# A change to a kernel

A Trainium2 kernel in Tile. Each change is traced through the code before it is run; then its result is given, and at the end why.

## The inputs

From the reference program:

~~~python
D_MODEL = 1024
BATCH = 1
SEQ = 256
DEPTH = 2
N_MIXERS = 2
HEAD_DIM = 128
GDN_HEADS = D_MODEL // HEAD_DIM
GDN_CONV = 4
GDN_CHUNK = 64
NSA_Q_HEADS = D_MODEL // HEAD_DIM
NSA_KV_HEADS = NSA_Q_HEADS // 4
CMP_LEN = 32
CMP_STRIDE = 16
SLC_BLOCK = 64
SLC_TOPK = 16
WINDOW = 512
NSA_Q_BLOCK = 64
MEM_TOKENS = 256
MEM_HEADS = 4
NUM_BUCKETS = 32
MAX_DISTANCE = 128
D_FF = ((8 * D_MODEL // 3 + 255) // 256) * 256
FFN_CONV = 3
MEM_WIDTH = MEM_HEADS * HEAD_DIM
MIX_WIDTH = D_MODEL + MEM_WIDTH
GDN_COLS = 4 * GDN_HEADS * HEAD_DIM + 2 * GDN_HEADS
NSA_KV_WIDTH = NSA_KV_HEADS * HEAD_DIM
NSA_COLS = NSA_Q_HEADS * HEAD_DIM + 6 * NSA_KV_WIDTH + 3 * NSA_Q_HEADS
N_GDN = (DEPTH + 1) // 2
N_NSA = DEPTH // 2
EPS = 1e-6
GRID_W = 64
CTX_LEN = 256
HEAD_DIM_2 = 64
ATTN_WIDTH = D_MODEL // 2
N_Q_HEADS = ATTN_WIDTH // HEAD_DIM_2
N_KV_HEADS = 2
Q_GROUP = N_Q_HEADS // N_KV_HEADS
KV_WIDTH = N_KV_HEADS * HEAD_DIM_2
ATTN_SCALE = HEAD_DIM_2 ** -0.5
Q_BLOCK = 128
N_MOD = 9
def setup_inputs(seed=0):
    out = dict(first_inputs(seed))
    for name, value in second_inputs(seed + 1).items():
        if name != "x":
            out[name + "_2"] = value
    return out
def setup_inputs(seed=0):
    import zlib
    import numpy as np
    out = dict(_drawn_inputs(seed))
    spreads = {}
    factors = {'norm_mix_w': 3.047,
     'norm_ffn_w': 2.767,
     'mem_norm_w': 8.0,
     'gdn_norm_w': 4.857,
     'nsa_cmp_pos_k': 8.0,
     'nsa_cmp_pos_v': 10.825,
     'ffn_conv_b': 4.04,
     'ctx_2': 5.216,
     'b_mod_2': 3.765,
     'qk_norm_g_2': 8.0,
     'pool_scale_2': 5.241,
     'v_norm_g_2': 5.536,
     'b_sp_2': 5.444,
     'rel_bias': 2.908}
    for name, (base, spread) in spreads.items():
        noise = np.random.default_rng([zlib.crc32(name.encode()), seed]).standard_normal(out[name].shape)
        drawn = base * np.exp(spread * noise) if base else spread * noise
        out[name] = __import__('jax').numpy.asarray(drawn.astype(out[name].dtype))
    for name, factor in factors.items():
        out[name] = (out[name] * factor).astype(out[name].dtype)
    return out
~~~

## The kernel

This version passes the check below. Parts that the changes do not touch are left out, as marked.

~~~python
import math
from contextlib import ExitStack
import numpy as np
import concourse.bass as bass
import concourse.tile as tile
from concourse import mybir
from concourse._compat import with_exitstack
F32 = mybir.dt.float32
F32R = mybir.dt.float32r
BF16 = mybir.dt.bfloat16
AF = mybir.ActivationFunctionType
OP = mybir.AluOpType
AX = mybir.AxisListType
P = 128
D = 1024
S = 256
KD = D // P
DFF = 2816
# ... lines 19 to 25 stand in the diff
    i = np.arange(P)
# ... lines 27 to 36 stand in the diff
    ang = np.stack([(t // 64).astype(np.float32)[:, None] * inv, (t % 64).astype(np.float32)[:, None] * inv], 1)
    co, si = np.cos(ang).astype(np.float32), np.sin(ang).astype(np.float32)
    cc = np.stack([co, co], 2).reshape(S, 64)
    ss = np.stack([-si, si], 2).reshape(S, 64)
    rope = np.stack([cc, ss], 1).reshape(2, P, 2 * 64)
    c[:, C_ROPE:C_ROPE + 256] = rope.transpose(1, 0, 2).reshape(P, 256)
    pool = np.zeros((S, 4, S), np.float32)
    for g, w in enumerate((2, 4, 8, 16)):
        lo, hi = np.clip(t - w // 2, 0, S), np.clip(t + w // 2, 0, S)
        a = ((t[:, None] >= lo[None, :]) & (t[:, None] < hi[None, :])) / (hi - lo).astype(np.float32)[None, :]
        pool[:, g] = a - np.eye(S)
    c[:, C_POOL:] = pool.reshape(2, P, 4 * S).transpose(1, 0, 2).reshape(P, 2048)
    d = 255 - np.arange(512)
    n = np.maximum(d, 0)
    logv = np.log(np.maximum(n, 1).astype(np.float32) / 16) / math.log(128 / 16)
    large = np.minimum(16 + (logv * 16).astype(np.int32), 31)
    b = np.where(n < 16, n, large)
# ... lines 54 to 57 left out
def bc(ap, dim, n):
    return ap.unsqueeze(dim).to_broadcast([*ap.shape[:dim], n, *ap.shape[dim:]])
def view(ap, shape):
    names = "abcd"[:len(shape)]
    return ap.rearrange(f"p ({' '.join(names)}) -> p {' '.join(names)}", **dict(zip(names[1:], shape[1:])))
def interleave(gens, width):
    gens, live = list(gens), []
    while gens or live:
        while gens and len(live) < width:
            live.append(gens.pop(0))
# ... lines 68 to 70 left out
def play(gens):
    for g in gens:
        next(g, None)
def pipeline(items, first, second, ahead):
    done = []
    for i in range(len(items) + ahead):
        if i < len(items):
            done.append(first(*items[i]))
        if i >= ahead:
            second(*items[i - ahead], done[i - ahead])
class Cols:
# ... lines 82 to 87 left out
    def k(self, k, sl=slice(None)):
# ... lines 89 to 94 left out
    def start(self):
        if self.w is None:
            self.w = self.load()
        return self.w
class Net:
    def __init__(self, ctx, tc, a, out):
        self.ctx, self.tc, self.nc, self.a, self.out = ctx, tc, tc.nc, a, out
        pool = lambda name, **k: ctx.enter_context(tc.tile_pool(name=name, **k))
        self.cst = pool("cst", bufs=1)
        self.wp = pool("wp", bufs=3)
        self.pg = pool("pg", bufs=20)
        self.scp = pool("scp", bufs=8)
        self.sm = pool("sm", bufs=4)
        self.mp = pool("mp", bufs=2)
        self.ps = pool("ps", bufs=8, space=bass.MemoryType.PSUM)
# ... lines 110 to 112 left out
    def page(self, name, shape=(1024,), dt=F32):
        self.n += 1
        t = self.pg.tile([P, 1024], dt, tag="pg", name=f"{name}{self.n}")
        n = int(np.prod(shape))
        return t[:, :n] if len(shape) == 1 else view(t[:, :n], shape)
    def sc(self, dt=F32):
        self.n += 1
        return self.scp.tile([P, 512], dt, tag="sc", name=f"sc{self.n}")
    def small(self, tag, n, bufs=None):
        self.n += 1
        return self.sm.tile([P, n], F32, tag=tag, name=f"{tag}{self.n}", bufs=bufs)
    def bank(self, tag="ps"):
        self.n += 1
        return self.ps.tile([P, 512], F32, tag=tag, bufs=7 if tag == "ps" else 1, name=f"{tag}{self.n}")
# ... lines 127 to 129 left out
    def first_constants(self):
        nc = self.nc
        self.c3 = self.cst.tile([P, 384], F32, name="c3")
        nc.sync.dma_start(self.c3[:, 0:128], self.a["cst"][:, 0:128])
        self.ident = self.c3[:, 0:128]
        self.triu = self.c3[:, 128:256]
        self.flip = self.c3[:, 256:384]
        self.mhalf = self.cst.tile([P, 16], F32, name="mhalf")
        nc.vector.memset(self.mhalf, -0.5)
        self.phalf = self.cst.tile([P, 4], F32, name="phalf")
        nc.vector.memset(self.phalf, 0.5)
        self.vec = self.cst.tile([P, 512], F32, name="vec")
        self.vcol = {}
        self.vectors([("norm_mix_w", 16)], 3 * P + 88)
    def vectors(self, group, c0):
        nc, a = self.nc, self.a
        t = self.sc()[:, 0:P]
        r = 0
        for name, n in group:
            if name[-1] in "01" and name.startswith("ffn_conv"):
                src = a[name[:-1]][int(name[-1])]
            else:
                src = a[name]
            nc.sync.dma_start(t[r:r + n], src.flatten().rearrange("(r c) -> r c", c=P))
            self.vcol[name] = c0 + r
            r += n
        ps = self.bank()
        self.tr(ps[:, :r], t[:r], self.ident[:r, :r])
        nc.vector.tensor_copy(self.vec[:, c0:c0 + r], ps[:, :r])
    def constants(self):
        nc = self.nc
        nc.sync.dma_start(self.c3[:, 128:384], self.a["cst"][:, 128:384])
        self.eye4 = self.cst.tile([P, 32], F32, name="eye4")
        nc.vector.tensor_reduce(self.eye4, self.ident.rearrange("p (j b) -> p b j", j=4), axis=AX.X, op=OP.add)
        self.ones = self.cst.tile([P, 4], F32, name="ones")
# ... lines 165 to 179 left out
    def w(self, src, shape, pages=False):
        self.n += 1
        kk, n = shape
        raw = self.wp.tile([P, 2048], F32, tag="raw", name=f"raw{self.n}")[:, :kk * n]
        rv = view(raw, shape)
        srcs = src if isinstance(src, list) else [src]
# ... lines 186 to 194 left out
        for i in range(2):
            rh = raw[:, i * m:(i + 1) * m]
            self.nc.scalar.activation(hi[i], rh, AF.Copy)
            for j in range(2):
                c = slice(j * m // 2, (j + 1) * m // 2)
                self.nc.vector.tensor_tensor(lo[i][:, c], rh[:, c], hi[i][:, c].bitcast(F32), op=OP.subtract)
        hi, lo = ([y for x in xs for y in ([x[:, k * n:(k + 1) * n] for k in range(kk // 2)])] for xs in (hi, lo))
        return list(zip(hi, lo))
    def wk(self, w, k, sl=slice(None)):
        return w[k][0][:, sl], w[k][1][:, sl]
    def split(self, hi, lo, src):
        self.nc.scalar.activation(hi, src, AF.Copy)
        self.nc.vector.tensor_tensor(lo, src, hi.bitcast(F32), op=OP.subtract)
    def mm(self, *a, **k):
        self.last = self.nc.tensor.matmul(*a, **k).ins
# ... lines 210 to 216 left out
    def steps(self):
        while True:
            self.step()
            yield
    def mm3(self, out, l, r, start, stop):
        mm = self.mm
        mm(out, l[0], r[0], start=start, stop=False)
        mm(out, l[0], r[1], start=False, stop=False)
        mm(out, l[1], r[0], start=False, stop=stop)
    def rstd(self, ss, n, scale, tag):
        r = self.small(tag, n)
        self.nc.vector.tensor_scalar(r, ss, scale, EPS, op0=OP.mult, op1=OP.add)
        self.nc.gpsimd.tensor_tensor(r, r, self.mhalf[:, :n], op=OP.pow)
        return r
    def sumsq(self, x):
        ss = self.small("ss", 2)
        for c in range(2):
            self.nc.scalar.activation(self.sc(BF16), x[:, c * 512:(c + 1) * 512], AF.Square, scale=1.0 / 32,
                                      accum_out=ss[:, c:c + 1])
        return ss
    def sumsq4(self, x, out):
        junk = self.sc()
# ... lines 239 to 246 left out
    def norm_t(self, x, t, outs, ss=None, later=False):
        nc = self.nc
        r = self.row_rstd(self.sumsq(x) if ss is None else ss)
        tok = slice(t * P, (t + 1) * P)
        xn = [self.sc() for _ in range(2)]
        nc.vector.tensor_scalar(xn[0], x[:, :512], r, None, op0=OP.mult)
        nc.scalar.activation(xn[1], x[:, 512:], AF.Copy, scale=r)
        if later:
            outs[0][2].rest.append(lambda: self.norm_cols(xn, tok, outs))
        else:
            self.norm_cols(xn, tok, outs)
    def norm_cols(self, xn, tok, outs):
        nc = self.nc
        for b in range(2):
            ps = view(self.transpose4([xn[b][:, k * P:(k + 1) * P] for k in range(4)]), (4, P))
            for gain, shift, o in outs:
                tmp = view(self.sc(), (4, P))
                for i in range(4):
# ... lines 265 to 268 left out
                    else:
                        nc.scalar.activation(tmp[:, i], ps[:, i], AF.Identity, scale=g, bias=f)
                    if i % 2:
                        j = slice(i - 1, i + 1)
                        self.split(o.hi[b][:, j, tok], o.lo[b][:, j, tok], tmp[:, j])
    def transpose4(self, ins):
        ps = self.bank()
        for i, x in enumerate(ins):
            r, c = x.shape
            self.tr(ps[:c, i * P:i * P + r], x, self.ident[:r, :r])
        return ps
    def wcols(self, src, c0, n, pages=False):
        return self.w(src[:, c0:c0 + n].rearrange("(k p) c -> p k c", p=P), [KD, n], pages)
    def ws(self, w, h, f, out):
        sl = slice(f * P, (f + 1) * P)
        for k in range(KD):
            self.mm3(out, self.wk(w, k, sl), h.k(k), k == 0, k == KD - 1)
    def xs(self, w, h, t, out):
        sl = slice(t * P, (t + 1) * P)
        for k in range(KD):
            self.mm3(out, h.k(k, sl), w[k], k == 0, k == KD - 1)
    def feature_steps(self, src, c0, n, h, consume):
        for g in range(n // 256):
            w = self.wcols(src, c0 + g * 256, 256)
            ps = self.bank()
            for f in range(2):
                self.ws(w, h, f, ps[:, f * S:(f + 1) * S])
                if f:
                    consume(2 * g, ps)
                yield
    def feature_rows(self, *args):
        for _ in self.feature_steps(*args):
            pass
# ... lines 302 to 313 stand in the diff
        for _ in self.token_steps(*args):
            pass
    def tail_rows(self, src, c0, n, h):
        nc = self.nc
        hw = (n + 512) // 2
        banks = [[self.bank() for _ in range(2)] for _ in range(2)]
        for q in range(4):
            w = self.w(src[q * 256:(q + 1) * 256, c0:c0 + 2 * hw].rearrange("(k p) c -> p k c", p=P), [2, 2 * hw])
            for t in range(2):
                for b in range(2):
                    for k in range(2):
                        self.mm3(banks[t][b][:, :hw], h.k(2 * q + k, slice(t * P, (t + 1) * P)),
                                 self.wk(w, k, slice(b * hw, (b + 1) * hw)),
                                 q == 0 and k == 0, q == 3 and k == 1)
        small = view(self.small("tail", 48, 1)[:, :2 * n], (2, n))
        qm = self.page("qm", (4, S))
        for t in range(2):
            nc.vector.tensor_copy(small[:, t], banks[t][0][:, :n])
            row = self.sc()
            nc.scalar.activation(row[:, :hw - n], banks[t][0][:, n:hw], AF.Copy, scale=P ** -0.5)
            nc.scalar.activation(row[:, hw - n:], banks[t][1][:, :hw], AF.Copy, scale=P ** -0.5)
            tp = self.transpose4([row[:, i * P:(i + 1) * P] for i in range(4)])
            nc.scalar.activation(qm[:, :, t * P:(t + 1) * P], view(tp, (4, P)), AF.Copy)
        return small, qm
    def down(self, nk, wsrc, lhs, done, streams=1, ahead=None, between={}):
        acc = {}
        pend = []
        def half(i, w, hs, t, s, c):
            h = hs[s][t]
            for k in range(2):
                cs = slice(c * 512, (c + 1) * 512)
                self.mm3(acc[s, t][c], (h[0][:, k], h[1][:, k]), self.wk(w, k, cs),
                         i == 0 and k == 0, i == nk - 1 and k == 1)
        def run(i, w, hs, t):
            for s in range(streams):
                if i == 0:
                    acc[s, t] = [self.bank("fill" if s and t and c else "ps") for c in range(2)]
                for c in range(2):
                    half(i, w, hs, t, s, c)
        for i in range(nk):
# ... lines 354 to 357 left out
            pend.append((i, w, hs))
# ... lines 359 to 376 left out
    def ffn(self, hs, w_up, w_down, done, conv=None, first=None, ahead=None, between={}):
# ... lines 378 to 381 left out
        if n == 1:
            w = first.start()
            vb = [self.bank() for _ in range(2)]
            for t in range(2):
                ps = self.bank()
# ... lines 387 to 390 left out
                for g in range(2):
                    self.xs(w[g], hs[0], t, ps[:, g * S:(g + 1) * S])
                row = self.sc()
                nc.scalar.activation(row, ps, AF.Copy)
                for g in range(2):
                    for f in range(2):
                        self.tr(vb[g][:, f * S + t * P:f * S + (t + 1) * P],
                                            row[:, (2 * g + f) * P:(2 * g + f + 1) * P], self.ident)
            early = {0: vb[0], 1: vb[1]}
        for g in range(NFC):
# ... lines 401 to 408 left out
            for half, s in order:
# ... lines 410 to 414 left out
                ps = self.bank()
# ... lines 416 to 420 left out
                y = gates[s] = self.sc()
                if conv is None:
                    nc.scalar.activation(y, ps, AF.Silu)
                    continue
                cw, cb = conv
                for f in range(2):
                    tap = lambda j: self.v(cw, j * 22 + 2 * g + f, 1)
                    p_, y_ = ps[:, f * S:(f + 1) * S], y[:, f * S:(f + 1) * S]
                    nc.scalar.activation(y_, p_, AF.Identity, scale=tap(2), bias=self.v(cb, 2 * g + f, 1))
                    for j in (1, 0):
                        d = 2 - j
                        nc.vector.scalar_tensor_tensor(y_[:, d:], p_[:, :S - d], tap(j), y_[:, d:],
                                                       op0=OP.mult, op1=OP.add)
                nc.scalar.activation(y, y, AF.Silu)
# ... lines 435 to 437 left out
        def lhs(s, i):
            hi, lo = self.sc(F32R), self.sc(F32R)
# ... lines 440 to 450 left out
    def mem_kv(self, layer, h):
        nc = self.nc
        km, vm = self.page("km", (4, S)), self.page("vm", (2, 512))
        src = self.a["mem_w_kv"][layer]
        keys = self.feature_steps(src, 0, 512, h,
                                  lambda f0, ps: nc.scalar.activation(km[:, f0:f0 + 2], view(ps, (2, S)), AF.Copy))
        def steps():
            yield from keys
            yield from self.token_steps(src, 512, h, lambda t, ps: nc.scalar.activation(vm[:, t], ps, AF.Copy))
        return (km, vm), steps()
    def mem_attend(self, qm, kv):
        nc = self.nc
        km, vm = kv
        out = [self.page("mo", (2, 4, P), F32R) for _ in range(2)]
        def unit(t, hp):
            ps = self.bank()
            for j in range(2):
                self.mm(ps[:, j * S:(j + 1) * S], qm[:, 2 * hp + j, t * P:(t + 1) * P],
                        km[:, 2 * hp + j], start=True, stop=True)
            p = self.softmax(view(ps, (2, S)))
            yield
            tp = self.transpose4([p[:, j, k * P:(k + 1) * P] for j in range(2) for k in range(2)])
            pt = self.sc()
            nc.scalar.activation(pt, tp, AF.Copy)
            yield
            pv = self.bank()
            for j in range(2):
                for k in range(2):
                    self.mm(pv[:, j * P:(j + 1) * P], vm[:, k, (2 * hp + j) * P:(2 * hp + j + 1) * P],
                            pt[:, (2 * j + k) * P:(2 * j + k + 1) * P], start=k == 0, stop=k == 1)
            self.split(out[t][:, 0, 2 * hp:2 * hp + 2], out[t][:, 1, 2 * hp:2 * hp + 2], view(pv[:, :256], (2, P)))
        return out, [unit(t, hp) for t in range(2) for hp in range(2)]
    def softmax(self, s):
        nc = self.nc
        _, a, n = s.shape
        mx, sm = self.small("mx", 8), self.small("smx", 8)
        nc.vector.tensor_reduce(mx[:, :a], s, axis=AX.X, op=OP.max, negate=True)
        p = view(self.sc(), (a, n))
        for i in range(a):
            nc.scalar.activation(p[:, i], s[:, i], AF.Exp, bias=mx[:, i:i + 1], accum_out=sm[:, i:i + 1])
        nc.vector.reciprocal(sm[:, :a], sm[:, :a])
        for i in range(a):
            nc.vector.tensor_scalar(p[:, i], p[:, i], sm[:, i:i + 1], None, op0=OP.mult)
        return p
    def gdn(self, h, first):
        nc, a = self.nc, self.a
        mm = self.mm
        tt, ts, stt = nc.vector.tensor_tensor, nc.vector.tensor_scalar, nc.vector.scalar_tensor_tensor
        src = a["gdn_w_in"][0]
        G = 4
        v2 = lambda x: view(x, (2, 8))
# ... lines 502 to 511 stand in the diff
        ba, qm = self.tail_rows(src, 4096, 16, h)
        gs = self.small("gs", 256, 1)
        hv, beta, x, e, zz, q2, g, gc, egc, negc, kd, c, nk, aq = (gs[:, i * 16:(i + 1) * 16] for i in range(14))
        for o, name in ((0, "gdn_dt_bias"), (8, "gdn_a_log")):
            nc.sync.dma_start(hv[:, o:o + 8], a[name].to_broadcast([P, 8]))
        nc.scalar.activation(hv[:, 8:16], hv[:, 8:16], AF.Exp)
        nc.scalar.activation(v2(beta), ba[:, :, 0:8], AF.Exp, scale=-1.0)
        ts(beta, beta, 1.0, None, op0=OP.add)
        nc.vector.reciprocal(beta, beta)
        tt(v2(x), ba[:, :, 8:16], bc(hv[:, 0:8], 1, 2), op=OP.add)
        stt(e, x, -1.0, x, op0=OP.mult, op1=OP.max)
        nc.scalar.activation(e, e, AF.Exp, scale=-1.0)
        ts(zz, e, 2.0, None, op0=OP.add)
        nc.vector.reciprocal(zz, zz)
        tt(zz, zz, e, op=OP.mult)
        tt(q2, zz, zz, op=OP.mult)
# ... lines 528 to 533 left out
        stt(v2(g), v2(x), -1.0, bc(hv[:, 8:16], 1, 2), op0=OP.mult, op1=OP.mult)
        def decays():
            ps = self.bank()
            mm(ps[:, 0:16], self.triu, g, start=True, stop=True)
            mm(ps[:, 16:32], self.ones[:, 0:1].to_broadcast([P, P]), g, start=True, stop=True)
            nc.vector.tensor_copy(gc, ps[:, 0:16])
            tt(kd, ps[:, 16:32], gc, op=OP.subtract)
# ... lines 541 to 543 left out
        def conv_steps(j, nm):
            dst = [self.page(nm, (8, P)) for _ in range(2)]
            def conv(f0, ps):
                y = self.sc()
                for f in range(2):
                    tap = lambda i: self.v("gdn_conv_w", i * 24 + j * 8 + f0 + f, 1)
                    p_, y_ = ps[:, f * S:(f + 1) * S], y[:, f * S:(f + 1) * S]
                    nc.scalar.activation(y_, p_, AF.Copy, scale=tap(3))
                    for i in (2, 1, 0):
                        d = 3 - i
                        stt(y_[:, d:], p_[:, :S - d], tap(i), y_[:, d:], op0=OP.mult, op1=OP.add)
                for n in range(2):
                    nc.scalar.activation(dst[n][:, f0:f0 + 2], view(y, (2, S))[:, :, n * P:(n + 1) * P], AF.Silu)
            return dst, self.feature_steps(src, j * D, D, h, conv)
        units = [(n, hg) for n in range(2) for hg in range(2)]
        grp = lambda t, hg: t[:, hg * 512:(hg + 1) * 512]
        LT, AT = {}, {}
        def unit(n, hg):
            heads = range(hg * G, hg * G + G)
            hs = slice(hg * G, hg * G + G)
            u0 = n * 8 + hg * G
            us = slice(u0, u0 + G)
            tk = self.transpose4([kT[n][:, i] for i in heads])
            self.sumsq4(tk, nk[:, us])
            pd = self.transpose4([gc[:, u:u + 1].to_broadcast([P, P]) for u in range(u0, u0 + G)])
            ts(nk[:, us], nk[:, us], EPS, None, op0=OP.add)
            nc.vector.reciprocal(c[:, us], nk[:, us])
            tt(c[:, us], c[:, us], beta[:, us], op=OP.mult)
            nc.gpsimd.tensor_tensor(nk[:, us], nk[:, us], self.phalf, op=OP.pow)
            if n == 0:
                tt(kd[:, us], kd[:, us], c[:, us], op=OP.mult)
            dec = self.sc()
            for i, (d_, p_) in enumerate(zip(four(dec), four(pd))):
                ts(d_, p_, gc[:, u0 + i:u0 + i + 1], 0.0, op0=OP.subtract, op1=OP.min)
            nc.scalar.activation(dec, dec, AF.Exp)
            for i, d_ in enumerate(four(dec)):
                stt(d_, d_, c[:, u0 + i:u0 + i + 1], self.triu, op0=OP.mult, op1=OP.mult)
            yield
            for dst, nm, other in ((LT, "LT", kT), (AT, "AT", qT)):
                if n not in dst:
                    dst[n] = self.page(nm)
                ps = self.bank()
                for i, p_ in zip(heads, four(ps)):
                    mm(p_, kT[n][:, i], other[n][:, i], start=True, stop=True)
                tt(grp(dst[n], hg), ps, dec, op=OP.mult)
            if n == 0:
                tt(kT[n][:, hs], blk(tk), bc(kd[:, us], 2, P), op=OP.mult)
            yield
            tq = self.transpose4([qT[n][:, i] for i in heads])
            self.sumsq4(tq, aq[:, us])
            ts(aq[:, us], aq[:, us], float(P), P * EPS, op0=OP.mult, op1=OP.add)
            nc.gpsimd.tensor_tensor(aq[:, us], aq[:, us], self.mhalf[:, :G], op=OP.pow)
# ... lines 596 to 601 stand in the diff
        play([ks] * 4)
        decays()
        qT, qs = conv_steps(0, "q")
        play([qs] * 3)
        hm.rest.pop(0)()
        play([qs] * 3)
        hm.finish()
# ... lines 609 to 665 stand in the diff
        def chunk(n):
            ys = {}
            if n:
                for hg, heads in hgs:
                    ps = self.bank()
                    for i, p_, s_ in zip(heads, four(ps), four(state[hg])):
                        mm(p_, kT[n][:, i], s_, start=True, stop=True)
                    for i, p_, r_ in zip(heads, four(ps), four(grp(NKV[n], hg))):
                        stt(r_, p_, negc[:, n * 8 + i:n * 8 + i + 1], r_, op0=OP.mult, op1=OP.add)
                yield
            for hg, heads in hgs:
                py = self.bank()
                for p_, l_, r_ in zip(four(py), four(grp(U[n], hg)), four(grp(NKV[n], hg))):
                    mm(p_, l_, r_, start=True, stop=True)
                y = ys[hg] = self.sc()
                nc.scalar.activation(y, py, AF.Copy)
            yield
            for hg, heads in hgs:
                if not n:
                    ps = self.bank()
                    for p_, l_, r_ in zip(four(ps), four(grp(KD_, hg)), four(ys[hg])):
                        mm(p_, l_, r_, start=True, stop=True)
                    self.n += 1
                    state[hg] = self.scp.tile([P, 512], F32, tag="st", name=f"st{hg}", bufs=2)
                    nc.scalar.activation(state[hg], ps, AF.Copy)
            for hg, heads in hgs:
                o = os_[n, hg] = self.sc()
                if n:
                    ps = self.bank()
                    for i, p_, s_ in zip(heads, four(ps), four(state[hg])):
                        mm(p_, qT[n][:, i], s_, start=True, stop=True)
                    tt(blk(o), blk(ps), bc(egc[:, n * 8 + hg * G:n * 8 + hg * G + G], 2, P), op=OP.mult)
                po = self.bank()
                for p_, l_, r_ in zip(four(po), four(grp(AT[n], hg)), four(ys[hg])):
                    mm(p_, l_, r_, start=True, stop=True)
                if n:
                    tt(o, o, po, op=OP.add)
                else:
                    nc.vector.tensor_copy(o, po)
                yield
        def output(n, hg):
            o = os_[n, hg]
            aqu = aq[:, n * 8 + hg * G:n * 8 + hg * G + G]
            so, f = self.small("cm", G), self.small("cs", G)
            self.sumsq4(o, so)
            tt(f, aqu, aqu, op=OP.mult)
            tt(f, f, so, op=OP.mult)
            rs = self.rstd(f, G, 1.0 / P, "rso")
            tt(f, aqu, rs, op=OP.mult)
            tt(blk(o), blk(o), bc(f, 2, P), op=OP.mult)
            tt(o, o, z[hg][:, n], op=OP.mult)
            yield
            po = self.transpose4(four(o))
            nw = self.v("gdn_norm_w", 0, 1)
            hi, lo = (m[:, hg * G:(hg + 1) * G] for m in mix[n])
            nc.scalar.activation(hi, blk(po), AF.Copy, scale=nw)
            stt(lo, blk(po), nw, hi.bitcast(F32), op0=OP.mult, op1=OP.subtract)
# ... lines 723 to 725 left out
        o00, o01, o10, o11 = (output(*u) for u in units)
        play([ch, o00, o01, ch, ch, ch, ch, o10, o11])
        return mix, mo, {0: lambda: play([o00, o01]), 1: lambda: play([o10, o11])}
# ... lines 729 to 734 left out
    def nsa_bias(self):
# ... lines 736 to 738 left out
        ps = self.bank()
        self.mm(ps[:8], tab[:33, 0:8], hot[:33, :512], start=True, stop=True)
        nc.scalar.activation(hot[:8, 512:], ps[:8], AF.Copy)
# ... lines 742 to 744 left out
        for i in range(3):
            r = self.page("R")
            src = bass.AP(tensor=scratch.tensor, offset=scratch.offset + i * P, ap=[[1, P], [512, 8], [1, P]])
            nc.sync.dma_start(view(r, (8, P)), src)
            self.rows.append(r)
    def nsa_flip(self, i):
        o = self.page("bias")
        for j in range(2):
            sl = slice(j * 512, (j + 1) * 512)
            ps = self.bank()
            self.mm(ps, self.flip, self.rows[i][:, sl], start=True, stop=True)
            self.nc.scalar.activation(o[:, sl], ps, AF.Copy)
        self.bias.append(view(o, (8, P)))
    def compress(self, kc, pos, w1, w2, feature_major, o):
        nc = self.nc
        flat = self.page("flat", (32, 32))
        nc.vector.memset(flat[:, :, 30:], 0.0)
        win = kc.rearrange("p g (m l) -> p g l m", l=16)
        for hf in range(2):
            for g in range(2):
                nc.vector.tensor_tensor(flat[:, hf * 16:(hf + 1) * 16, g * 15:(g + 1) * 15], win[:, g, :, hf:hf + 15],
                                        bc(pos[:, hf * 16:(hf + 1) * 16], 2, 15), op=OP.add)
        yield
        ps = self.bank()
        for hf in range(2):
            self.n += 1
            raw = view(self.wp.tile([P, 2048], F32, tag="raw", name=f"raw{self.n}")[:, :2048], (16, P))
            nc.sync.dma_start(raw, w1[hf * 2048:(hf + 1) * 2048].rearrange("(l p) e -> p l e", p=P))
            for l in range(16):
                j = l % 4
                self.mm(ps[32 * j:32 * j + 32, :P], flat[:, hf * 16 + l], raw[:, l],
                                 start=hf == 0 and l < 4, stop=hf == 1 and l >= 12, tile_position=(0, 32 * j))
        w2t = self.sc()[:, :P]
        nc.sync.dma_start(w2t, w2)
        part = self.sc()[:, :P]
        nc.vector.tensor_copy(part, ps[:, :P])
        yield
        ps = self.bank()
        self.mm(ps[:, :32], part, self.eye4, start=True, stop=True)
        hid = self.sc()[:, :30]
        nc.scalar.activation(hid, ps[:, :30], AF.Silu)
        yield
        ps = self.bank()
        if feature_major:
            self.mm(ps[:, :30], w2t, hid, start=True, stop=True)
            nc.vector.tensor_copy(o, ps[:, :30])
            return
        for g in range(2):
            self.mm(ps[:15, g * P:(g + 1) * P], hid[:, g * 15:(g + 1) * 15], w2t, start=True, stop=True)
        nc.vector.tensor_copy(o, ps[:15, :256])
    def nsa_ahead(self):
        return Ahead(lambda: [self.wcols(self.a["nsa_w_in"][0], c0, 256, True) for c0 in (1792, 2304)])
    def nsa(self, h, first):
        nc, a = self.nc, self.a
        mm = self.mm
        tt, ts = nc.vector.tensor_tensor, nc.vector.tensor_scalar
        src = a["nsa_w_in"][0]
        two = lambda ps: view(ps, (2, S))
        vt = self.page("v", (2, 2, 256))
        w = first.start()
        for t in range(2):
            ps = self.bank()
            for j in range(2):
                self.xs(w[j], h, t, ps[:, j * S:(j + 1) * S])
            nc.scalar.activation(vt[:, :, t], view(ps, (2, S)), AF.Copy)
        hm = self.mem_norm(1)
        kcv = self.page("kcv", (2, 2, S))
        self.feature_rows(src, D, 512, h, lambda f0, ps: nc.scalar.activation(kcv[:, f0 // 2], two(ps), AF.Copy))
# ... lines 813 to 818 left out
        ks, kw = (self.feature_steps(src, c0, 256, h, lambda f0, ps, j=j: nc.scalar.activation(
            ksw[:, :, j], two(ps), AF.Copy)) for c0, j in ((1536, 0), (2048, 1)))
        play([ck, cv, ks])
        hm.finish()
        play([ks, ck, kw, ck, cv, kw, ck, cv, ks, kw])
        kvm, kv = self.mem_kv(1, hm)
        play([kv] * 6 + [cv])
        gates, qm = self.tail_rows(src, 2560, 24, h)
        gates = gates.rearrange("p t c -> p (t c)")
        nc.scalar.activation(gates, gates, AF.Exp, scale=-1.0)
# ... lines 829 to 833 left out
        def queries(g):
            return self.feature_steps(src, g * 512, 512, h, lambda f0, ps: nc.scalar.activation(
                qT[g][:, f0:f0 + 2], two(ps), AF.Copy, scale=P ** -0.5))
        mix = [None, None]
        def unit(t, g):
            tok = slice(t * P, (t + 1) * P)
            nk = (t + 1) * P
            hs = slice(4 * g, 4 * g + 4)
# ... lines 842 to 849 left out
            for i in range(4):
                ps = view(self.bank()[:, :2 * nk], (2, nk))
                mm(ps, qT[g][:, i, tok], ksw[:, g, :, :nk], start=True, stop=True)
                s_ = view(self.sc()[:, :2 * nk], (2, nk))
                for k in range(t + 1):
                    sl = slice(k * P, (k + 1) * P)
                    tt(s_[:, :, sl], ps[:, :, sl], bc(bias[1 - t + k][:, 4 * g + i], 1, 2), op=OP.add)
# ... lines 857 to 860 left out
                if i == 1:
                    yield
            ps = self.bank()
            for i in range(4):
                mm(ps[:, i * 16:i * 16 + 15], qT[g][:, i, tok], kc[:, g], start=True, stop=True)
            pc = view(self.sc()[:, :64], (4, 16))[:, :, :15]
            pcs = view(ps[:, :64], (4, 16))
            tt(pc[:, :, 0:7], pcs[:, :, 0:7], bias[1 - t][:, hs, 31:P:16], op=OP.add)
            tt(pc[:, :, 7:15], pcs[:, :, 7:15], bias[2 - t][:, hs, 15:P:16], op=OP.add)
# ... lines 870 to 872 left out
            tt(pc, pc, bc(cm, 2, 15), op=OP.subtract)
            nc.scalar.activation(pc, pc, AF.Exp)
            nc.vector.reciprocal(sm, sm)
            tt(smv, smv, gt[:, :, 1:3], op=OP.mult)
# ... lines 877 to 879 left out
            tt(csum, csum, gt[:, :, 0], op=OP.mult)
            tt(pc, pc, bc(csum, 2, 15), op=OP.mult)
            for j in range(2):
                for i in range(4):
                    p_, s_ = pr[j][:, i], smv[:, i, j:j + 1]
                    if i == 3:
                        ts(p_, p_, s_, None, op0=OP.mult)
                    elif i == 2:
                        nc.gpsimd.tensor_scalar(p_, p_, s_, None, op0=OP.mult)
                    else:
                        nc.scalar.activation(p_, p_, AF.Copy, scale=s_)
            yield
# ... lines 892 to 894 left out
            pt = self.sc()
            nc.scalar.activation(pt[:15], tp[:15], AF.Copy)
            pend, first = (vc[:, g], pt[:15]), True
            po = None
            for j in range(2):
                for k in range(t + 1):
                    tp = self.transpose4([pr[j][:, i, k * P:(k + 1) * P] for i in range(4)])
                    pt = self.sc()
                    nc.scalar.activation(pt, tp, AF.Copy)
                    if first:
                        po = self.bank()
                    mm(po, *pend, start=first, stop=False)
                    pend, first = (vt[:, j, k, g * P:(g + 1) * P], pt), False
                    yield
            mm(po, *pend, start=False, stop=True)
# ... lines 910 to 913 left out
        play([A, A, q, B, B, A, q, A, A, q, B, B, q])
        mo, (m0, m1, m2, m3) = self.mem_attend(qm, kvm)
        play([B, m0, C, B, m1, C, B, m0, m1, m2, m0, m1])
        return mix, mo, {i: lambda x=x: play(x) for i, x in enumerate(
            [[C, m2, m3, C], [m2, m3, C, E], [m3, E], [E, E, E, E, E]])}
# ... lines 919 to 927 left out
    def residual(self, rows, then, gates=None, scale=1.0):
        nc = self.nc
        def done(s, t, banks):
            ss = self.small("ss", 2)
            for c in range(2):
                cs = slice(c * 512, (c + 1) * 512)
# ... lines 934 to 936 left out
                else:
                    tmp = self.sc()
                    nc.vector.tensor_tensor(tmp, banks[c], gates[s][:, cs], op=OP.mult)
                    nc.vector.scalar_tensor_tensor(x, tmp, scale, x, op0=OP.mult, op1=OP.add)
                nc.scalar.activation(self.sc(BF16), x, AF.Square, scale=1.0 / 32, accum_out=ss[:, c:c + 1])
            then(s, t, ss)
        return done
    def norm_after(self, x, mods, gates=None, scale=1.0):
        out = []
        def then(s, t, ss):
            if not out:
                out.append(self.cols("h"))
            self.norm_t(x[t], t, [(*mods(), out[0])], ss, t == 1)
        return out, self.residual([x], then, gates, scale)
    def block1(self):
        nc, a = self.nc, self.a
        self.x = [self.cst.tile([P, D], F32, name=f"x{t}") for t in range(2)]
# ... lines 954 to 982 left out
        def final(s, t, ss):
            r = self.row_rstd(ss)
            nc.vector.scalar_tensor_tensor(x[t], x[t], r, fin, op0=OP.mult, op1=OP.mult)
            if not out:
                out.append(self.cols("h"))
# ... lines 988 to 992 left out
    def mod_init(self):
        nc = self.nc
        self.cc = self.cst.tile([P, KD, 32], F32, name="cc")
        cv = self.cc.rearrange("p k (r j) -> p k r j", j=2)
        for j, n in enumerate(("c_2", "c_ctx_2")):
            nc.scalar.activation(cv[:, :, :, j], bc(self.v(n, 0, 8), 2, 16), AF.Silu)
        self.modd = [self.dr.tile([2, 9 * D], F32, name=f"mod{i}") for i in range(2)]
        self.modc = [self.cst.tile([P, 2 - i, 72], F32, name=f"modc{i}") for i in range(2)]
    def mod_rows(self, layer):
# ... lines 1002 to 1005 left out
        def load():
# ... lines 1007 to 1009 left out
            raws.append(view(self.mp.tile([P, 2048], F32, tag="mraw", name=f"mraw{self.n}"), (kk, nb * 512)))
# ... lines 1011 to 1014 left out
        for n, (g, nb, k0) in enumerate(blocks):
            if n + 1 < len(blocks):
                load()
            if k0 == 0:
                ps = self.bank("fill")
            kk = 4 // nb
            for k in range(kk):
                for j in range(nb):
                    self.mm(ps[32 * j:32 * j + 32], self.cc[:, k0 + k], raws[n][:, k, j * 512:(j + 1) * 512],
                            start=k0 + k == 0, stop=k0 + k == KD - 1, tile_position=(0, 32 * j))
            yield
# ... lines 1026 to 1029 left out
            m = self.mp.tile([P, 512], F32, tag="mb", name=f"mb{self.n}")
# ... lines 1031 to 1033 left out
            for j in range(nb):
                if 2 * g + j // 2 in (2, 5, 8):
                    c0 = g * 2048 + j * 512
                    nc.sync.dma_start(self.modd[layer][:, c0:c0 + 512], m[32 * j:32 * j + 2])
# ... lines 1038 to 1041 left out
    def mod_cols(self, layer, g, nb, m):
        nc = self.nc
        np_ = 32 * nb
        ps = self.bank("fill")
        for i in range(4):
            self.tr(ps[:, i * P:i * P + np_], m[:np_, i * P:(i + 1) * P], self.ident[:np_, :np_])
# ... lines 1048 to 1060 left out
    def gates2(self):
        g = self.mp.tile([P, 2 * D], F32, tag="mraw", name="gates2")
        return [self.bcast(self.modd[0][c, 2 * D:3 * D], g[:, c * D:(c + 1) * D]) for c in range(2)]
    def mixer_a(self, hs, first):
        h = hs[0]
        nc, a = self.nc, self.a
        mm = self.mm
        tt, ts = nc.vector.tensor_tensor, nc.vector.tensor_scalar
        src = a["w_in_a_2"][0]
        cst = self.page("ropeg")
        nc.sync.dma_start(cst[:, :256], a["cst"][:, C_ROPE:C_ROPE + 256])
        qg = a["qk_norm_g_2"][0]
        nc.sync.dma_start(cst[:, 256:384], bass.AP(tensor=qg.tensor, offset=qg.offset, ap=[[0, P], [1, 128]]))
        gq = view(cst[:, 256:384], (2, 64))
        pw = cst[:, 384:896]
        nc.sync.dma_start(view(pw, (4, P)), a["pool_w_2"][0].rearrange("g p c -> p g c"))
        pl = self.page("pl", (2, 512))
        kv = self.page("kv")
        kT, vt = kv[:, :512], view(kv[:, 512:], (4, P))
# ... lines 1080 to 1082 left out
        for j in range(2):
            c4 = view(cst[:, :256], (2, 2, 64))
            tt(tab[:, :, j, 0], c4[:, :, 0], bc(gq[:, j], 1, 2), op=OP.mult)
            for b in range(2):
                hv = lambda z: z.rearrange("p t (r b d) -> p t r b d", r=2, b=2)[:, :, :, b]
                other = gq[:, j].rearrange("p (r b d) -> p r b d", r=2, b=2)[:, :, 1 - b]
                for t in range(2):
                    tt(hv(tab[:, :, j, 1])[:, t], hv(c4[:, :, 1])[:, t], other, op=OP.mult)
        def head_scale(x, n):
            sq = view(self.sc()[:, :n * 64], (n, 64))
            ss = self.small("mx", 8)[:, :n]
            o = view(self.sc()[:, :n * 64], (n, 64))
# ... lines 1095 to 1097 left out
            tt(o, x, bc(r, 2, 64), op=OP.mult)
            return o
        def rotate(x, n, t, j, out):
            o, y = (view(self.sc()[:, :n * 64], (n, 64)) for _ in range(2))
            hv = lambda z: z.rearrange("p n (r b d) -> p n r b d", r=2, b=2)
            sv = tab[:, t, j, 1].rearrange("p (r b d) -> p r b d", r=2, b=2)
            for r in range(2):
                for b in range(2):
                    tt(hv(y)[:, :, r, b], hv(x)[:, :, r, 1 - b], bc(sv[:, r, b], 1, n), op=OP.mult)
            nc.gpsimd.tensor_tensor(o, x, bc(tab[:, t, j, 0], 1, n), op=OP.mult)
            tt(out, o, y, op=OP.add)
# ... lines 1109 to 1113 left out
        def put_queries(t, q2):
            tp = self.transpose4([q2[:, i * P:(i + 1) * P] for i in range(4)])
            nc.scalar.activation(qT[:, :, t * P:(t + 1) * P], view(tp, (4, P)), AF.Copy, scale=0.125)
        def keys_in(s, t):
            ps = self.bank()
            self.xs(wkv, hs[1 - s], t, ps[:, :S])
            return ps
        def keys(s, t, ps):
            nc.scalar.activation(vt[:, 2 * s + t], ps[:, 128:256], AF.Copy)
# ... lines 1123 to 1126 left out
            else:
                tt(view(k, (2, 64)), x, bc(gq[:, 1], 1, 2), op=OP.mult)
            return k
        def put_keys(s, ks):
            tp = self.transpose4(ks)
            nc.vector.tensor_copy(kT[:, s * S:(s + 1) * S], tp[:, :S])
        def rows(w, t):
            ps = self.bank()
            for k in range(KD):
                self.mm3(ps, h.k(k, slice(t * P, (t + 1) * P)), w[k // 4][k % 4], k == 0, k == KD - 1)
# ... lines 1137 to 1139 left out
        wp = self.w512(src, 768)
# ... lines 1141 to 1167 left out
        def pool_out(g, m):
            ps = self.bank()
            mm(ps[:, :S], pw[:, g * P:(g + 1) * P], m[:, :S], start=True, stop=True)
            sc = self.v("pool_scale_2", g, 1)
            for t in range(2):
                hi, lo, p_ = mix[t][0][:, 4 + g], mix[t][1][:, 4 + g], ps[:, t * P:(t + 1) * P]
# ... lines 1174 to 1205 left out
        heads = [[attend(t, i) for i in range(4)] for t in range(2)]
# ... lines 1207 to 1210 left out
    def mixer_c(self, h, first):
        nc, a = self.nc, self.a
        mm = self.mm
        src = a["w_in_c_2"][0]
# ... lines 1215 to 1223 left out
        def mul(f0, ps):
# ... lines 1225 to 1232 left out
            for f in range(2):
                pv = lambda x: view(x, (2, 2, P))[:, :, f]
# ... lines 1235 to 1254 left out
        ctx = self.mp.tile([P, 2 * D], F32, tag="mraw", name="ctx")
# ... lines 1256 to 1336 left out
~~~

## The check

Each version is built for the chip and then run in the instruction-level simulator with its race detector on. The run must end, and the outputs must be finite and agree with the reference within bounds. A version can fail by a data race, a semaphore race, a deadlock, NaN or inf, wrong values, a read of memory that it has not written, or a refusal by the build. The simulator fills memory that was never written with NaN and refuses most reads of bytes that still belong to an earlier tile. Tile gives a tile its slot at its first write; tiles of one tag take their slots in the order in which the code first writes them, while other ready work may be reordered; a deadlock over slots is found when the kernel is built. The race detector takes semaphore waits and drains, with what follows from them, as order. Queue order serves between TensorE's matmuls and transposes, except in the row-tile case below; on another engine it does not order a compute instruction's write after an earlier compute instruction's read, whatever the distance. It also counts as data races, when nothing orders them, two engines on one PSUM bank and 32-partition quadrant, reads included; two matmuls from different row tiles of one tiling mode into one bank and quadrant; and two Pool instructions in which different Q7 cores both read or both write the same 16 partitions, the cores being counted from each operand's start partition. A wait on an engine's compute instruction covers its earlier compute instructions. Most reads of SBUF or PSUM bytes last written under another tensor's name are refused, padding included.

## Change 1, to the kernel above

~~~diff
--- before.py
+++ after.py
@@ -19,7 +19,7 @@
 NFC = DFF // 256
 EPS = 1e-6
 NEG = -1.0e30
-C_ID, C_TRIU, C_FLIP, C_MASK, C_ROPE, C_POOL = 0, 128, 256, 384, 1280, 1536
+C_ID, C_TRIU, C_FLIP, C_MASK, C_ROPE, C_POOL = 0, 128, 256, 384, 544, 800
 C_END = C_POOL + 2048
 def shape_constants():
     c = np.zeros((P, C_END), np.float32)
@@ -27,10 +27,10 @@
     c[:, C_ID:C_ID + P] = np.eye(P)
     c[:, C_TRIU:C_TRIU + P] = (i[:, None] <= i[None, :])
     c[:, C_FLIP:C_FLIP + P] = (i[:, None] + i[None, :] == P - 1)
-    for n in range(7):
+    r, b = i[:, None] % 32, i[None, :32]
+    for n in range(5):
         s = 1 << n
-        m = ((i[None, :] // s) % 2 == 1) & (i[:, None] // s == i[None, :] // s - 1)
-        c[:, C_MASK + n * P:C_MASK + (n + 1) * P] = m
+        c[:, C_MASK + n * 32:C_MASK + (n + 1) * 32] = ((b // s) % 2 == 1) & (r // s == b // s - 1)
     half = 32
     inv = (np.float32(10000.0) ** (-np.arange(0, half, 2, dtype=np.float32) / np.float32(half))).astype(np.float32)
     t = np.arange(S)
@@ -302,12 +302,14 @@
     def w512(self, src, c0, pages=False):
         return [self.w(src[q * 512:(q + 1) * 512, c0:c0 + 512].rearrange("(k p) c -> p k c", p=P), [4, 512], pages)
                 for q in range(2)]
-    def token_steps(self, src, c0, h, consume, w=None):
+    def token_steps(self, src, c0, h, consume, w=None, halves=False):
         w = self.w512(src, c0) if w is None else w
         for t in range(2):
             ps = self.bank()
             for k in range(KD):
                 self.mm3(ps, h.k(k, slice(t * P, (t + 1) * P)), w[k // 4][k % 4], k == 0, k == KD - 1)
+                if halves and k == 3:
+                    yield
             consume(t, ps)
             yield
     def token_rows(self, *args):
@@ -502,10 +504,10 @@
         blk = lambda x: view(x, (G, P))
         four = lambda x: [x[:, i * P:(i + 1) * P] for i in range(G)]
         z = []
-        def zgate(c, w=None):
+        def zgate(c, w=None, halves=False):
             z.append(self.page("z", (2, 512)))
             return self.token_steps(src, 3 * D + c * 512, h, lambda t, ps: nc.scalar.activation(
-                z[c][:, t], ps, AF.Silu), w)
+                z[c][:, t], ps, AF.Silu), w, halves)
         play([zgate(0, first.start())] * 2)
         self.constants()
         self.mod_init()
@@ -596,6 +598,93 @@
             yield
             tv = self.transpose4([vT[n][:, i] for i in heads])
             tt(vT[n][:, hs], blk(tv), bc(nk[:, us], 2, P), op=OP.mult)
+        def levels():
+            tv, vm, ms = self.page("TL"), self.page("V"), self.page("lm", (2, 512))
+            T, L, V, mask = tv[:, :512], tv[:, 512:], vm[:, :512], vm[:, 512:672]
+            nc.sync.dma_start(mask, a["cst"][:, C_MASK:C_MASK + 160])
+            t64 = self.page("t64", (16, 64))
+            nc.vector.memset(t64[0:32, :, 32:64], 0.0)
+            Q = [slice(32 * b, 32 * b + 32) for b in range(4)]
+            all_ = [(n, h) for n in range(2) for h in range(8)]
+            heads = lambda x: view(x, (16, 32))
+            full = lambda n, r, c: view(LT[n], (8, P))[r, :, c]
+            part = lambda x, n, b: view(x, (2, 8, 32))[Q[b], n]
+            at = lambda n, h: slice((8 * n + h) * 32, (8 * n + h + 1) * 32)
+            def masked(lev):
+                m = ms[:, lev % 2]
+                tt(heads(m), heads(L), bc(mask[:, lev * 32:(lev + 1) * 32], 1, 16), op=OP.mult)
+                return m
+            for n in range(2):
+                for b in range(4):
+                    if b % 2:
+                        nc.vector.tensor_copy(part(L, n, b), full(n, Q[b], Q[b]))
+                    else:
+                        nc.scalar.activation(part(L, n, b), full(n, Q[b], Q[b]), AF.Copy)
+            tt(heads(V), bc(self.eye4, 1, 16), heads(masked(0)), op=OP.subtract)
+            nc.vector.transpose(T, V)
+            m = masked(1)
+            yield
+            for lev in range(1, 5):
+                ps = self.bank()
+                for u in all_:
+                    for q in Q:
+                        mm(ps[q, at(*u)], m[q, at(*u)], T[q, at(*u)], start=True, stop=True)
+                x = self.sc()
+                nc.scalar.activation(x, ps, AF.Copy)
+                if lev < 4:
+                    m = masked(lev + 1)
+                yield
+                ps = self.bank()
+                for u in all_:
+                    for q in Q:
+                        mm(ps[q, at(*u)], V[q, at(*u)], x[q, at(*u)], start=True, stop=True)
+                tt(T, T, ps, op=OP.subtract)
+                nc.vector.transpose(V, T)
+                yield
+            ps = self.bank()
+            for n, h in all_:
+                for b in (0, 2):
+                    mm(ps[Q[b + 1], at(n, h)], LT[n][Q[b], h * P + 32 * b + 32:h * P + 32 * b + 64], T[Q[b], at(n, h)],
+                       start=True, stop=True)
+            x = self.sc()
+            nc.scalar.activation(x[Q[1]], ps[Q[1]], AF.Copy)
+            nc.vector.tensor_copy(x[Q[3]], ps[Q[3]])
+            for b in range(2):
+                nc.gpsimd.tensor_copy(t64[Q[b], :, Q[b]], heads(T)[Q[b]])
+            for n in range(2):
+                for b in (2, 3):
+                    nc.gpsimd.tensor_copy(full(n, Q[b], Q[b]), part(V, n, b))
+            yield
+            pt, pv = self.bank(), self.bank()
+            for n, h in all_:
+                mm(pt[Q[1], at(n, h)], V[Q[1], at(n, h)], x[Q[1], at(n, h)], start=True, stop=True)
+            for n, h in all_:
+                for b in (0, 2):
+                    mm(pv[Q[b], at(n, h)], x[Q[b + 1], at(n, h)], V[Q[b + 1], at(n, h)], start=True, stop=True)
+            nc.scalar.activation(t64[Q[1], :, 0:32], heads(pt)[Q[1]], AF.Copy, scale=-1.0)
+            for b in (2, 0):
+                for n in range(2):
+                    nc.vector.tensor_scalar(full(n, Q[b], Q[b + 1]), part(pv, n, b), -1.0, None, op0=OP.mult)
+            yield
+            xs = []
+            for n in range(2):
+                ps = self.bank()
+                for h in range(8):
+                    mm(ps[64:128, h * 64:(h + 1) * 64], LT[n][0:64, h * P + 64:(h + 1) * P], t64[0:64, n * 8 + h],
+                       start=True, stop=True)
+                xs.append(self.sc())
+                nc.scalar.activation(xs[n][64:128], ps[64:128], AF.Copy)
+            for n in range(2):
+                for b in range(2):
+                    nc.gpsimd.tensor_copy(full(n, Q[b], Q[b]), part(V, n, b))
+            yield
+            for n in range(2):
+                ps = self.bank()
+                for h in range(8):
+                    mm(ps[0:64, h * 64:(h + 1) * 64], xs[n][64:128, h * 64:(h + 1) * 64],
+                       LT[n][64:128, h * P + 64:(h + 1) * P], start=True, stop=True)
+                nc.vector.tensor_scalar(full(n, slice(0, 64), slice(64, 128)), view(ps, (8, 64))[0:64], -1.0, None,
+                                        op0=OP.mult)
         kT, ks = conv_steps(1, "k")
         play([ks] * 4)
         hm = self.mem_norm(0)
@@ -609,57 +698,15 @@
         play([qs] * 2)
         u00, u01, u10, u11 = (unit(*u) for u in units)
         kvm, kv = self.mem_kv(0, hm)
-        play([kv, kv, u00, kv, kv, u00, u01, kv, u01, kv])
+        play([kv, kv, u00, kv, kv, u00, u10, kv, u10, u01, kv, u01])
         vT, vs = conv_steps(2, "v")
-        play([vs])
         mo, (m0, m1, m2, m3) = self.mem_attend(qm, kvm)
-        play([m0, vs, u10, vs, m0, u10, m1, vs, m0, u11, vs, m1, u11, m2, vs, m1, u00, m3, vs, m2, u01, vs, m3, m2,
-              u10, m3, u11])
+        z1 = zgate(1, None, True)
+        lv = levels()
+        play([vs, u11, m0, vs, u11, m1, vs, lv, m0, u00, vs, lv, m1, u10, m0, vs, lv, m2, m1, vs, lv, m3, m2, vs,
+              lv, m3, u01, vs, lv, m2, u11, m3, z1, lv, u00, u10, z1, lv, u01, u11, lv, z1, lv, lv, z1, lv, lv])
         flat = lambda x: x.rearrange("p a b -> p (a b)")
-        KD_, NKV = flat(kT[0]), [flat(x) for x in vT]
-        mask = self.page("mask")
-        nc.sync.dma_start(mask[:, :896], a["cst"][:, C_MASK:C_MASK + 896])
-        z1 = zgate(1)
-        T, U = {}, {}
-        def masked(lev, n, hg):
-            lm = self.sc()
-            tt(blk(lm), blk(grp(LT[n], hg)), bc(mask[:, lev * P:(lev + 1) * P], 1, G), op=OP.mult)
-            return lm
-        def start(n):
-            U[n] = self.page("U")
-            for hg in range(2):
-                tt(blk(grp(U[n], hg)), bc(self.ident, 1, G), blk(masked(0, n, hg)), op=OP.subtract)
-            yield
-            T[n] = self.page("T")
-            for hg in range(2):
-                nc.scalar.activation(grp(T[n], hg), self.transpose4(four(grp(U[n], hg))), AF.Copy)
-        l0, l1 = (start(n) for n in range(2))
-        play([l0, z1, u00, u01, l0, z1, l1, u10, u11, l1])
-        for lev in range(1, 7):
-            lms, xs = {}, {}
-            for u in units:
-                lms[u] = masked(lev, *u)
-            for n, hg in units:
-                px = self.bank()
-                for p_, l_, r_ in zip(four(px), four(lms[n, hg]), four(grp(T[n], hg))):
-                    mm(p_, l_, r_, start=True, stop=True)
-                x_ = xs[n, hg] = self.sc()
-                nc.scalar.activation(x_, px, AF.Copy)
-            for n, hg in units:
-                py = self.bank()
-                t_, u_ = grp(T[n], hg), grp(U[n], hg)
-                for p_, l_, r_ in zip(four(py), four(u_), four(xs[n, hg])):
-                    if lev < 6:
-                        mm(p_, l_, r_, start=True, stop=True)
-                    else:
-                        mm(p_, r_, l_, start=True, stop=True)
-                if lev < 6:
-                    tt(t_, t_, py, op=OP.subtract)
-                else:
-                    tt(u_, u_, py, op=OP.subtract)
-            if lev < 6:
-                for n, hg in units:
-                    nc.scalar.activation(grp(U[n], hg), self.transpose4(four(grp(T[n], hg))), AF.Copy)
+        KD_, NKV, U = flat(kT[0]), [flat(x) for x in vT], LT
         state, os_ = {}, {}
         mix = [[self.page("mix", (8, P), F32R) for _ in range(2)] for _ in range(2)]
         hgs = [(hg, range(hg * G, hg * G + G)) for hg in range(2)]
~~~

### Trace

1. Hunks in order.
 - Constants: `C_MASK` shrinks from 896 to 160 columns; `C_ROPE` becomes 544 and `C_POOL` 800.
 - `shape_constants`: five masks of 32 columns.
 - `token_steps`: an optional yield after k == 3, inside an open bank.
 - `zgate`: passes `halves`.
 - New `levels()`: four pages (tag "pg"), banks, `sc` tiles, 32x32 and 64x64 matmul tiles, DVE transposes, and Pool copies on partition slices.
 - Play lists are rewritten; the old inversion is removed; `U = LT`.

2. Constants. 384 + 5*32 = 544, and 544 + 256 = 800. The DMA reads 160 columns from `C_MASK` into `vm[:, 512:672]`, which is 160 wide. `r` is [128,1] and `b` is [1,32], so each mask is [128,32]. For n=0 columns are odd and the row is one less; for n=4, s=16, columns 16..31 and rows 0..15. Both are right. `b` is assigned again later, before its other use.

3. Generator counts. `levels` yields once, then 2*4 times, then after the 32-level product, after `pt`/`pv`, and after `xs`: 12 yields, 13 parts. `lv` occurs 13 times. `vs` occurs 8 times for four groups of two. Each m occurs 3 times. `z1` occurs 4 times: t=0 half and end, t=1 half and end. Each unit gets 4 parts over both lists. Nothing is left unplayed.

4. Does `levels` read an unwritten `LT`? `u00`, `u10`, `u01` play two parts in the first list, and `u11` plays its second before the first `lv`. All 16 heads exist. Fourth parts read `vT`; the earliest is `u00` after `lv7`, and the eighth `vs` precedes `lv6`. Closed by that order.

5. Pages, 20 slots. Where `Cols` stores `h` is left out. Counting four "pg" pages for `h`, the old code would hold 21 at `T[0]` (h 4, z 2, k 2, q 2, v 2, LT 2, AT 2, mo 2, mask, U, T), yet it builds; so `h` does not take four there. Without it, taking all of these as still held, the count at `mo[1]`, written by the third part of m2, is: z0, qm, k 2, q 2, km, vm, v 2, LT 2, AT 2 make 14, plus V, t64, TL, lm make 18, plus mo 2 make 20. The third part of m3 ends vm before `z1` writes its page. It fits with nothing spare. `mix` comes after the four level pages end.

6. Banks and `sc`. `vs` and `z1` each hold at most one bank over a yield, and never both. Levels use at most two (`pt`, `pv`). The total is below 7. `sc`: up to three live p/pt tiles, one x, one y and one junk, below 8.

7. Algebra inside 32. `V = I - m0`, `T` is V transposed block by block, exactly the 32x32 grid that the Trainium skill's VectorE page gives. Level lev: x = m^T T, then V^T x = T m^T T, subtracted from T. At lev 4 s=16 completes the 32 block. `masked(lev+1)` writes the other half of `ms`.

8. Level 32. `ps[Q[b+1]]` = LT^T T_b. `pt` = V1^T x gives the lower T block, stored negated into `t64[Q[1], :, 0:32]`. `pv` = x^T V gives U0 L U1, stored negated at (Q[b], Q[b+1]). The upper right of `t64` is zero from the memset, and the diagonals come from T. Level 64: x = L^T T64, then x^T U64. U64 at 64:128 is read from `LT`, whose blocks (2,2), (3,3) and (2,3) are written in earlier parts and whose (3,2) is zero from `triu` in `dec`. Right.

9. Unwritten bytes? `x` is read only at Q[1] and Q[3], both copied. `xs[n]` is read only at 64:128. `t64` is read at 0:64, all four blocks written. `ps` in the last part is read at 0:64 only. No NaN path.

10. PSUM conflicts. Inner levels pair row tile q with quadrant q. At level 32, Q[b] goes to Q[b+1] only; `pv` is the reverse in another bank; level 64 has one row tile per half. No quadrant takes two row tiles. ACT reads `ps[Q[1]]` while DVE reads `ps[Q[3]]`: different quadrants. `pt` and `pv` are separate banks. The products carry no `tile_position`; start partitions are all 0/32/64/96, which is what the skill's TensorE page derives the tile from. How the builder derives it is not printed.

11. Operands. The DVE two-input ops start at partition 0. Pool copies touch SBUF only. `z1` halves keep one accumulation group in its own bank, so other `start=True` products do not clear its bits.

12. Pool instructions. The added ones are `nc.gpsimd.tensor_copy(t64[Q[b], :, Q[b]], heads(T)[Q[b]])` and the copies into `full(n, Q[b], Q[b])`. With cores counted from the operand's start, the b=1 copy has core 0 on partitions 32-47 and core 1 on 48-63, reading and writing. Q[2] gives cores 0 and 1 partitions 64-95, and Q[3] 96-127. Among themselves the same core always serves the same 16.

13. Which Pool instruction stands before them? The third part of each unit: `nc.gpsimd.tensor_tensor(aq[:, us], aq[:, us], self.mhalf[:, :G], op=OP.pow)`, on all 128 partitions, so core 2 reads and writes 32-47. The last is u11's, between `lv6` and `lv7`; the copies are in `lv10` and `lv12`. Core 2 there and core 0 in the copy both read and both write partitions 32-47, which the check counts unless ordered.

14. Is there an order? The copy waits for DVE (`T`). Does any DVE, ACT or PE instruction before it wait for the aq power? Part four of a unit reads `nk`, whose power was issued in part one, earlier on Pool; that wait does not cover aq. `aq` is next read in `output`, after the levels. The column slices of `gs` are disjoint. The Pool queue itself gives no order between cores, as the skill's GPSIMD page warns. No printed line closes this.

15. After the copies: `rso` powers in `output` depend on products that read `LT`, so each waits on the Pool copies into the `LT[n]` that its products read. That side is likely ordered.

16. Weighing. Algebra, counts, banks and pages come out right, with pages at exactly 20. The open fault is the sliced Pool copies against the full-width aq powers, with no printed wait between them. It rests on the check's rule covering different bytes in the same 16 partitions. The forecast is a data race; a pass remains possible if the rule needs common bytes or an unseen wait intervenes.

Verdict before the run: it fails with a data race (chance of passing: 42 in 100).

### Result

The version deadlocked.

~~~text
DeadlockException: Deadlock detected!
Tile mraw288_2974 (needed by I-2975, InstDMACopy from kernel.py::1058) is waiting for a slot of tag 'mraw' of pool 'mp' (bufs=2); all of that tag's slots are held by mraw282_2929, mraw283_2931.
Tile mb462_5063 (needed by I-5064, InstDMACopy from kernel.py::1078) is waiting for a slot of tag 'mb' of pool 'mp' (bufs=2); all of that tag's slots are held by mb353_3424, mb411_4404.
Tile wh214_2313 (needed by I-2315, InstActivation from kernel.py::197) is waiting for a slot of tag 'wh' of pool 'wp' (bufs=3); all of that tag's slots are held by wh182_1810, wh199_2053, wh213_2303.
Tile TL166_1642 (needed by I-1648, InstActivation from kernel.py::622) is waiting for a slot of tag 'pg' of pool 'pg' (bufs=20); all of that tag's slots are held by AT122_1301, AT133_1391, LT120_1294, LT131_1384, V167_1643, hh5_114, hh6_115, hl7_116, hl8_117, k55_482, k56_483, km110_1142, q88_804, q89_805, qm49_435, t64169_1646, v142_1467, v143_1468, vm111_1143, z25_170.
Tile raw293_3008 (needed by I-3009, InstDMACopy from kernel.py::188) is waiting for a slot of tag 'raw' of pool 'wp' (bufs=3); all of that tag's slots are held by raw214_2311, raw279_2905, raw287_2952.
If the tiles on a line above must be live at the same time, raise bufs= for their tag or give some of them another tag.
  line 1381, in kernel: nc = build(arrays)
  line 1375, in build: with tile.TileContext(nc) as tc:
~~~

## Trying a fix

`TL166` cannot take a "pg" slot: all 20 are held. Four are `hh5`, `hh6`, `hl7`, `hl8`, so `h` does occupy four pages. Step 5 missed that `q[0]` dies after the third parts of `u00` and `u01`, which explains the old fit. At the first `lv` the holders are h 4, z 1, qm 1, k 2, q 2, km and vm 2, v 2, LT 2, AT 2, that is 18; `V167` and `t64169` make 20, and `TL` and `lm` need two more. `h` must wait for the later `vs` and `z1`, which the new play list puts behind `lv`. The other four lines (mraw, mb, wh, raw) are likely later work stalled behind this. A repair can free pages before `levels` starts; reordering that list does so without more memory.

~~~diff
--- before.py
+++ after.py
@@ -704,6 +704,6 @@
         z1 = zgate(1, None, True)
         lv = levels()
-        play([vs, u11, m0, vs, u11, m1, vs, lv, m0, u00, vs, lv, m1, u10, m0, vs, lv, m2, m1, vs, lv, m3, m2, vs,
-              lv, m3, u01, vs, lv, m2, u11, m3, z1, lv, u00, u10, z1, lv, u01, u11, lv, z1, lv, lv, z1, lv, lv])
+        play([vs, u11, vs, u11, vs, u00, vs, u01, vs, m0, vs, u10, vs, m1, vs, u11, z1, m0, z1, m1, z1, z1,
+              lv, m0, lv, m2, lv, m1, lv, m3, lv, m2, lv, u00, lv, m3, lv, u10, lv, m2, lv, u01, lv, m3, lv, u11, lv])
         flat = lambda x: x.rearrange("p a b -> p (a b)")
         KD_, NKV, U = flat(kT[0]), [flat(x) for x in vT], LT
~~~

Every generator keeps its number of parts. With `vs`, `z1` and the third parts of `u00` and `u01` first, `h` and `q[0]` end before `levels`: 14 pages, 18 with the four new ones, 19 with `mo[0]`; `qm` and `km` end before `mo[1]`. At most two bank groups stay open. The remaining risk is the Pool race of steps 12 to 14. The last aq power now comes earlier, and a ready `tt(f, aqu, aqu)` moved forward on DVE could order it, but nothing printed guarantees that. Chance of passing: 62 in 100.

The patched version passed the check.

The run confirms that the new order, with `vs`, `z1` and the third parts of the units before `levels`, closes the slot deadlock; the patched version was not run on a chip. The patch cures the fault for the check: the last readers of the four pages of `h` and of `q[0]` now come before the first writes of the level pages. That `hh5` to `hl8` are the pages of `h` is read from their names and number, since the lines of `Cols` that make them are left out. Freeing pages before `levels` is one repair and not the only one: the message also names more buffers or another tag. The patch gives up the interleaving of `vs` and `z1` with `levels` in the list, while `m0` to `m3` and the fourth parts still interleave. No Pool race was reported, but the run does not show which wait or rule clears it.

## Why change 1 failed

The check's rules decide it: a tile takes its slot at its first write, first writes of one tag keep program order, and a slot comes back only after its last reader. A reader that needs a first write queued behind the one that waits can never free one. Here the fifth to eighth parts of `vs` and all of `z1` read `h` and write banks whose first writes come after those of the second part of `levels`, and that part needs `TL` and `lm`. Before the change `levels` did not exist: the inversion began when the mem attention was over, with fewer pages held, so the pool sufficed.

On a chip. The build stops while the instructions are being ordered, so no program exists and nothing reaches a chip.

The trace in hindsight. Step 5 went wrong: "so `h` does not take four there". It took 21 pages at `T[0]` and a passing build as proof that `h` was not in the pool. The count itself was one too high: `q[0]` has no reader after the third parts of `u00` and `u01`, since `chunk` reads `qT[n]` only for n=1. With `h` at four, the old code held exactly 20 there.

Adding 4 to the trace's own 14 gives 18, and two more fill the pool before TL. The step also looked only at `mo[1]`, not at the first `lv`. Its count at `mo[1]` has the same slip, since the third part of `u01` comes before the third part of m2 and `q[0]` is no longer held there. With `h` at four and one page of q, and with `qm` and `km` ended by the first part of m3, that point would need 21 pages, so "It fits with nothing spare" is false.

Step 16 repeats the error in "with pages at exactly 20", and its forecast of a data race was not the failure that came.

The Pool race of steps 12 to 14 was not reported: the patched version keeps the same copies and aq powers, in another order of play. Which wait or rule clears them is not shown.

To carry over. When a change adds pages to a full tag and moves them before older work, list the holders at each first write and ask which can end without a first write, of that tag or of another, that is queued behind the one that waits. When a count comes out one too high for a build that passes, look for a holder whose last reader comes earlier in the code before striking a whole group off the list.
